# A change to a kernel

A Trainium2 kernel in Tile. Each change is traced through the code before it is run; then its result is given, and at the end why.

## The inputs

From the reference program:

~~~python
D_MODEL = 1024
BATCH = 1
SEQ = 1024
DEPTH = 2
CHUNK = 64
N_A = DEPTH // 2
N_B = DEPTH - N_A
GMLP_BLOCK = 128
GATE_DIM = 2 * D_MODEL
A_GROUPS = 8
A_GROUP_DIM = GATE_DIM // A_GROUPS
B_HEADS = 8
QK_NOPE = 128
QK_ROPE = 64
V_HEAD = 128
Q_LORA = 384
KV_LORA = 256
ROPE_THETA = 10000.0
Q_BLOCK = 128
D_FF = 4 * D_MODEL
EPS = 1e-6
kernel_name = "yoco_gmlp_mla_sqrelu_trunk"
_drawn_inputs = setup_inputs
def setup_inputs(seed: int = 0) -> dict:
    key = jax.random.key(seed)
    ks = jax.random.split(key, 24)
    def nrm(k, shape, fan_in, mult=1.0):
        return jax.random.normal(k, shape, jnp.float32) * (mult * fan_in ** -0.5)
    def gain(k, shape):
        return 1.0 + 0.05 * jax.random.normal(k, shape, jnp.float32)
    x = jax.random.normal(ks[0], (BATCH, SEQ, D_MODEL), jnp.float32)
    offset = jax.random.randint(ks[1], (BATCH, 1), 0, 4096, dtype=jnp.int32)
    positions = offset + jnp.arange(SEQ, dtype=jnp.int32)[None, :]
    return {
        "x": x,
        "positions": positions,
        "norm_mix_g": gain(ks[2], (DEPTH, D_MODEL)),
        "norm_mlp_g": gain(ks[3], (DEPTH, D_MODEL)),
        "a_w_in": nrm(ks[4], (N_A, D_MODEL, 2 * GATE_DIM), D_MODEL),
        "a_ln_v_g": gain(ks[5], (N_A, GATE_DIM)),
        "a_ln_v_b": 0.02 * jax.random.normal(ks[6], (N_A, GATE_DIM), jnp.float32),
        "a_w_s": nrm(ks[7], (N_A, A_GROUPS, GMLP_BLOCK, GMLP_BLOCK), GMLP_BLOCK, 0.5),
        "a_b_s": 1.0 + 0.1 * jax.random.normal(ks[8], (N_A, A_GROUPS, GMLP_BLOCK), jnp.float32),
        "a_w_out": nrm(ks[9], (N_A, GATE_DIM, D_MODEL), GATE_DIM),
        "b_w_q_a": nrm(ks[10], (N_B, D_MODEL, Q_LORA), D_MODEL),
        "b_q_norm_g": gain(ks[11], (N_B, Q_LORA)),
        "b_w_q_b": nrm(ks[12], (N_B, Q_LORA, B_HEADS * (QK_NOPE + QK_ROPE)), Q_LORA),
        "b_w_o": nrm(ks[13], (N_B, B_HEADS * V_HEAD, D_MODEL), B_HEADS * V_HEAD),
        "kv_src_norm_g": gain(ks[14], (D_MODEL,)),
        "kv_w_a": nrm(ks[15], (D_MODEL, KV_LORA + QK_ROPE), D_MODEL),
        "kv_a_norm_g": gain(ks[16], (KV_LORA,)),
        "kv_w_b": nrm(ks[17], (KV_LORA, B_HEADS * (QK_NOPE + V_HEAD)), KV_LORA),
        "mlp_w1": nrm(ks[18], (DEPTH, D_MODEL, D_FF), D_MODEL),
        "mlp_w2": nrm(ks[19], (DEPTH, D_FF, D_MODEL), D_FF, 0.5),
        "final_norm_g": gain(ks[20], (D_MODEL,)),
    }
def setup_inputs(seed=0):
    import zlib
    import numpy as np
    out = dict(_drawn_inputs(seed))
    spreads = {}
    factors = {'a_ln_v_g': 4.544,
     'a_ln_v_b': 8.0,
     'b_q_norm_g': 8.0,
     'kv_src_norm_g': 5.178,
     'kv_a_norm_g': 5.189}
    for name, (base, spread) in spreads.items():
        noise = np.random.default_rng([zlib.crc32(name.encode()), seed]).standard_normal(out[name].shape)
        drawn = base * np.exp(spread * noise) if base else spread * noise
        out[name] = __import__('jax').numpy.asarray(drawn.astype(out[name].dtype))
    for name, factor in factors.items():
        out[name] = (out[name] * factor).astype(out[name].dtype)
    return out
~~~

## The kernel

This version passes the check below.

~~~python
import math
from contextlib import ExitStack
import concourse.bass as bass
import concourse.tile as tile
from concourse import mybir
from concourse.masks import make_identity
from concourse._compat import with_exitstack
F32 = mybir.dt.float32
F32R = mybir.dt.float32r
I32 = mybir.dt.int32
BF16 = mybir.dt.bfloat16
AF = mybir.ActivationFunctionType
ALU = mybir.AluOpType
AX = mybir.AxisListType
PSUM = bass.MemoryType.PSUM
DRAM = bass.MemoryType.DRAM
P = 128
S = 1024
D = 1024
NT = S // P
NK = D // P
GATE = 2 * D
GROUPS = 8
BLK = 128
H = 8
DN = 128
DR = 64
DV = 128
QL = 384
KVL = 256
DFF = 4 * D
EPS = 1e-6
THETA = 10000.0
CHUNK = 64
NEG = -3.0e38
N_SLOT = 31
N_W = 6
N_WR = 4
N_ST = 4
N_T2 = 7
def _inv_2pi_pieces(n):
    import numpy as np
    from fractions import Fraction
    pi = Fraction(314159265358979323846264338327950288419716939937510, 10 ** 50)
    rest = 1 / (2 * pi)
    out = []
    for _ in range(n):
        e = math.floor(math.log2(abs(float(rest))))
        q = Fraction(2) ** (e - 11)
        v = round(rest / q) * q
        out.append(float(v))
        rest -= v
    return out
@with_exitstack
def trunk_kernel(ctx: ExitStack, tc: tile.TileContext, ins, out):
    nc = tc.nc
    cpool = ctx.enter_context(tc.tile_pool(name="cpool", bufs=1))
    act = ctx.enter_context(tc.tile_pool(name="act", bufs=N_SLOT))
    wp = ctx.enter_context(tc.tile_pool(name="wp", bufs=N_W))
    wrp = ctx.enter_context(tc.tile_pool(name="wrp", bufs=N_WR))
    stp = ctx.enter_context(tc.tile_pool(name="stp", bufs=N_ST))
    t2p = ctx.enter_context(tc.tile_pool(name="t2p", bufs=N_T2))
    dpool = ctx.enter_context(tc.tile_pool(name="dpool", bufs=1, space=DRAM))
    psp = ctx.enter_context(tc.tile_pool(name="psp", bufs=8, space=PSUM))
    uid = [0]
    def nm(s):
        uid[0] += 1
        return f"{s}{uid[0]}"
    def slot(shape, dt, name):
        return act.tile(shape, dt, tag="s", name=nm(name))
    def wslot(shape, dt, name):
        return wp.tile(shape, dt, tag="w", name=nm(name))
    def t2(shape, name, dt=F32):
        return t2p.tile(shape, dt, tag="t2", name=nm(name))
    def ps(name):
        return psp.tile([P, 512], F32, tag="ps", name=nm(name))
    def flat(ap):
        return ap.rearrange("p a b -> p (a b)")
    tmp = t2([P, 2, P], "tmp0")
    make_identity(nc, tmp[:, 0])
    identr = cpool.tile([P, P], F32R, name="identr")
    nc.vector.tensor_copy(identr, tmp[:, 0])
    nc.vector.memset(tmp[:, 1], 1.0)
    onesr = cpool.tile([P, P], F32R, name="onesr")
    nc.vector.tensor_copy(onesr, tmp[:, 1])
    ident = identr.bitcast(F32)
    ones = onesr.bitcast(F32)
    rows = [
        ("mix0", ins["norm_mix_g"][0], 8), ("mix1", ins["norm_mix_g"][1], 8),
        ("mlp0", ins["norm_mlp_g"][0], 8), ("mlp1", ins["norm_mlp_g"][1], 8),
        ("lng", ins["a_ln_v_g"][0], 16), ("lnb", ins["a_ln_v_b"][0], 16),
        ("final", ins["final_norm_g"], 8), ("src", ins["kv_src_norm_g"], 8),
        ("qn", ins["b_q_norm_g"][0], 3), ("kvn", ins["kv_a_norm_g"], 2),
    ]
    nrow = sum(n for _, _, n in rows)
    gT = cpool.tile([P, nrow], F32, name="gT")
    gcol = {}
    r0 = 0
    for name, ap, n in rows:
        gcol[name] = r0
        r0 += n
    def load_gains(part):
        grow = t2([nrow, P], "grow")
        n0 = n1 = gcol[part[0][0]]
        for name, ap, n in part:
            nc.scalar.dma_start(grow[n1 - n0:n1 - n0 + n, :], ap.rearrange("(r p) -> r p", p=P))
            n1 += n
        gps = ps("gps")
        nc.tensor.transpose(gps[:, :n1 - n0], grow[:n1 - n0], ident[:n1 - n0, :n1 - n0])
        nc.vector.tensor_copy(gT[:, n0:n1], gps[:, :n1 - n0])
    xin = ins["x"].rearrange("o (t p) d -> (o t) p d", p=P)
    xt = []
    for t in range(4, NT):
        xx = slot([P, D], F32, "x")
        nc.sync.dma_start(xx, xin[t])
        xt.append(xx)
    load_gains(rows[:1])
    def gain(name, k):
        c = gcol[name] + k
        return gT[:, c:c + 1]
    def rsqrt(dst, src, mult, n):
        xx = cpool.tile([P, 8], F32, tag="rs_x", bufs=2, name=nm("rsx"))[:, :n]
        ii = cpool.tile([P, 8], I32, tag="rs_i", bufs=2, name=nm("rsi"))[:, :n]
        aa = cpool.tile([P, 8], F32, tag="rs_a", bufs=2, name=nm("rsa"))[:, :n]
        yy = cpool.tile([P, 8], F32, tag="rs_y", bufs=2, name=nm("rsy"))[:, :n]
        nc.vector.tensor_scalar(xx, src, mult, EPS, op0=ALU.mult, op1=ALU.add)
        nc.vector.tensor_scalar(ii, xx.bitcast(I32), 1, None, op0=ALU.logical_shift_right)
        nc.vector.tensor_scalar(yy.bitcast(I32), ii, -1.0, float(0x5F3759DF), op0=ALU.mult, op1=ALU.add)
        for it in range(3):
            nc.vector.scalar_tensor_tensor(aa, yy, -0.5, xx, op0=ALU.mult, op1=ALU.mult)
            nc.vector.tensor_tensor(aa, aa, yy, op=ALU.mult)
            nc.vector.scalar_tensor_tensor(dst if it == 2 else yy, aa, 1.5, yy, op0=ALU.add, op1=ALU.mult)
    def tok_sums(ssq, j, name):
        p = ps(name)
        for t in range(4):
            nc.tensor.matmul(p[:, t:t + 1], lhsT=ssq[:, (4 * j + t) * P:(4 * j + t + 1) * P], rhs=ones[:, 0:1],
                             start=True, stop=True)
        return p[:, 0:4]
    def bcast_rows(dst, col, j):
        pp = ps("bcp")
        for t in range(4):
            dg = cpool.tile([P, P], F32, tag="dg", bufs=2, name=nm("dg"))
            nc.scalar.mul(dg, ident, col[:, 4 * j + t:4 * j + t + 1])
            nc.tensor.matmul(pp[:, t * P:(t + 1) * P], lhsT=ones, rhs=dg, start=True, stop=True)
        nc.scalar.copy(dst[:, j * 512:(j + 1) * 512], pp)
    def split(hi, lo, src, eng=nc.vector):
        nc.scalar.copy(hi, src)
        eng.tensor_tensor(lo, src, hi.bitcast(F32), op=ALU.subtract)
    def split_gain(hi, lo, src, g):
        nc.scalar.mul(hi, src, g)
        nc.vector.scalar_tensor_tensor(lo, src, g, hi.bitcast(F32), op0=ALU.mult, op1=ALU.subtract)
    PASSES = ((0, 0), (0, 1), (1, 0))
    def quarter(raw):
        q = []
        for r in raw:
            x = [slot([P, 2, 512], F32R, "xq") for _ in range(2)]
            split(flat(x[0]), flat(x[1]), flat(r))
            q += [[part[:, p] for part in x] for p in range(2)]
        return q
    def tsum(dst, a, b):
        for x, y, z in zip(dst, a, b):
            nc.vector.tensor_tensor(flat(x), flat(y), flat(z), op=ALU.subtract)
    def w_piece(src):
        w = wslot([P, 2, 4, P], F32R, "w")
        split(w[:, 0], w[:, 1], src)
        return w
    newest = [None]
    def prod(o, w, xq, first):
        for p in range(4):
            for ip, (wi, xi) in enumerate(PASSES):
                mm = nc.tensor.matmul(o, lhsT=w[:, wi, p, :], rhs=xq[p][xi],
                                      start=first and p == 0 and ip == 0, stop=p == 3 and ip == 2,
                                      skip_group_check=True)
        newest[0] = mm.ins
    def load_rows(src, k_par, csl, pool=None):
        shape = [P, 4, csl.stop - csl.start]
        r = slot(shape, F32, "wr") if pool == "s" else wrp.tile(shape, F32, tag="wr", name=nm("wr"))
        nc.sync.dma_start(r, src[k_par][:, :, csl])
        return r
    def by_parity(w):
        return w.rearrange("(p i q) c -> i q p c", i=2, q=P)
    class Resident:
        def __init__(self, raw, flip):
            self.raw, self.flip = raw, flip
            self.B, self.X = None, {}
        def __getitem__(self, n):
            f, raw = self.flip, self.raw
            if n not in self.X:
                if n in (1, 2, 3):
                    self.X[n] = quarter(raw[{1: (0, f), 2: (1, f), 3: (1, 1 - f)}[n]])
                    return self.X[n]
                if self.B is None:
                    self.B = {(a, b): raw[(a, b ^ f)] for a in range(2) for b in range(2)}
                B = self.B
                if n == 5:
                    T1 = [slot([P, 2, 512], F32, "T1") for _ in range(2)]
                    tsum(T1, B[0, 1], B[0, 0])
                    B[0, 0] = T1
                elif n == 6:
                    tsum(B[0, 0], B[1, 1], B[0, 0])
                elif n == 7:
                    tsum(B[0, 1], B[1, 1], B[0, 1])
                elif n == 4:
                    tsum(B[0, 0], B[1, 0], B[0, 0])
                self.X[n] = quarter(B[0, 1] if n == 7 else B[0, 0])
            return self.X[n]
    def pair_block(X, R, finish):
        lo, hi = slice(0, P), slice(P, 2 * P)
        a, c = ps("a"), ps("c")
        A11, A21, A12, A22 = R[0][:, :, lo], R[0][:, :, hi], R[1][:, :, lo], R[1][:, :, hi]
        w1 = w_piece(A11)
        S1 = stp.tile([P, 4, P], F32, tag="st", name=nm("S1"))
        nc.vector.tensor_tensor(S1, A21, A22, op=ALU.add)
        S2 = stp.tile([P, 4, P], F32, tag="st", name=nm("S2"))
        nc.vector.tensor_tensor(S2, S1, A11, op=ALU.subtract)
        nc.vector.tensor_tensor(A21, A11, A21, op=ALU.subtract)
        prod(a, w1, X[1], True)
        yield 1
        o11 = t2([P, 512], "o11")
        nc.scalar.copy(o11, a)
        prod(c, w_piece(S1), X[5], True)
        yield 5
        o22 = t2([P, 512], "o22")
        nc.scalar.copy(o22, c)
        w6 = w_piece(S2)
        nc.vector.tensor_tensor(S2, A12, S2, op=ALU.subtract)
        prod(a, w6, X[6], False)
        yield 6
        o12 = t2([P, 512], "o12")
        nc.scalar.copy(o12, a)
        prod(c, w_piece(S2), X[3], False)
        yield 3
        nc.vector.tensor_tensor(o12, c, o12, op=ALU.add)
        finish(0, 1, o12, False)
        prod(a, w_piece(A21), X[7], False)
        yield 7
        nc.vector.tensor_tensor(o22, a, o22, op=ALU.add)
        finish(1, 1, o22, False)
        b = ps("b")
        prod(b, w_piece(A12), X[2], True)
        yield 2
        nc.vector.tensor_tensor(o11, b, o11, op=ALU.add)
        finish(0, 0, o11, False)
        prod(a, w_piece(A22), X[4], False)
        yield 4
        finish(1, 0, a, True)
    def run(g):
        for _ in g:
            pass
    def scratch(n, name):
        return dpool.tile([n, 2, 2, 2, P, 2, 512], F32, name=name)
    h_d = [scratch(1, f"h_d{i}")[0] for i in range(4)]
    class Seven:
        def __init__(self, nch, flip, name):
            self.d = dpool.tile([nch, 7, 2, P, 2, 512], F32, name=name)
            self.flip = flip
            self.got = {}
        def store(self, n, f, t):
            nc.sync.dma_start(self.d[f // 4, n - 1, f % 4 // 2][:, f % 2], t)
        def put(self, f, i, j, t):
            b = j ^ self.flip
            B = self.got.setdefault(f, {})
            B[i, b] = t
            if (i, b) != (0, 1):
                self.store({(0, 0): 1, (1, 0): 2, (1, 1): 3}[i, b], f, t)
            def minus(n, x, y, into=None):
                t = t2([P, 512], f"T{n}") if into is None else into
                nc.vector.tensor_tensor(t, x, y, op=ALU.subtract)
                self.store(n, f, t)
                B[n] = t
            if 5 not in B and (0, 0) in B and (0, 1) in B:
                minus(5, B[0, 1], B[0, 0], B[0, 1] if 7 in B else None)
            if 7 not in B and (0, 1) in B and (1, 1) in B:
                minus(7, B[1, 1], B[0, 1], B[0, 1] if 5 in B else None)
            if 6 not in B and 5 in B and 7 in B:
                minus(6, B[1, 1], B[5], B[1, 1])
            if 4 not in B and 6 in B and (1, 0) in B:
                minus(4, B[1, 0], B[6])
            if 4 in B:
                del self.got[f]
    y_q = [Seven(4, 1, f"y_d{i}") for i in range(2)]
    g_q = Seven(2, 1, "g_d")
    o_q = Seven(1, 1, "o_d")
    NF = DR // 2
    cosT = cpool.tile([P, NT, NF], F32, name="cosT")
    sinT = cpool.tile([P, NT, NF], F32, name="sinT")
    def rope_tables():
        import numpy as np
        pos = t2([NT, 2, P], "pos")
        pos_i = pos[:, 0].bitcast(I32)
        nc.sync.dma_start(pos_i, ins["positions"].rearrange("o (t p) -> (o t) p", p=P))
        nc.vector.tensor_copy(pos[:, 1], pos_i)
        pps = ps("pps")
        nc.tensor.transpose(pps[:, :NT], pos[:, 1], ident[:NT, :NT])
        posT = cpool.tile([P, NT], F32, name="posT")
        nc.vector.tensor_copy(posT, pps[:, :NT])
        invf = (THETA ** (-np.arange(0, DR, 2) / float(DR))).astype(np.float32)
        fr = slot([P, 4, NT * NF], F32, "rope_f")
        i2 = slot([P, 4, NT * NF], F32R, "rope_i")
        it, rr = i2[:, 0:2].bitcast(I32), i2[:, 2]
        ang, lo, acc, f = (fr[:, i] for i in range(4))
        invt = cpool.tile([P, NF], F32, name="invt")
        for j in range(NF):
            nc.gpsimd.memset(invt[:, j:j + 1], float(invf[j]))
        yield
        for t in range(NT):
            nc.gpsimd.tensor_scalar(ang[:, t * NF:(t + 1) * NF], invt, posT[:, t:t + 1], None, op0=ALU.mult)
        yield
        nc.vector.tensor_copy(rr, ang)
        hi = rr.bitcast(F32)
        nc.vector.tensor_tensor(lo, ang, hi, op=ALU.subtract)
        pieces = _inv_2pi_pieces(5)
        first = True
        for a, ps_ in ((hi, pieces[:5]), (lo, pieces[:4])):
            for c in ps_:
                nc.vector.tensor_scalar(it[:, 0], a, c, None, op0=ALU.mult)
                nc.vector.scalar_tensor_tensor(acc if first else f, a, c, it[:, 0], op0=ALU.mult, op1=ALU.subtract)
                if not first:
                    nc.vector.tensor_tensor(acc, acc, f, op=ALU.add)
                first = False
                yield
        nc.vector.tensor_copy(it[:, 0], acc)
        nc.vector.tensor_tensor(acc, acc, it[:, 0], op=ALU.subtract)
        yield
        def wrap(u):
            nc.vector.scalar_tensor_tensor(u, u, 0.5, u, op0=ALU.is_gt, op1=ALU.subtract)
            nc.vector.scalar_tensor_tensor(u, u, 0.5, u, op0=ALU.is_gt, op1=ALU.subtract)
        wrap(acc)
        nc.vector.tensor_scalar(f, acc, 0.25, None, op0=ALU.add)
        wrap(f)
        yield
        nc.scalar.activation(flat(sinT), acc, AF.Sin, scale=2.0 * math.pi)
        nc.scalar.activation(flat(cosT), f, AF.Sin, scale=2.0 * math.pi)
    def rope(dst, src, t0, nt, nh, eng=nc.vector):
        c = cosT[:, t0:t0 + nt, :].unsqueeze(2).broadcast_to([P, nt, nh, NF])
        s = sinT[:, t0:t0 + nt, :].unsqueeze(2).broadcast_to([P, nt, nh, NF])
        x1, x2 = src[:, :, :, 0:NF], src[:, :, :, NF:DR]
        for (p1, p2, op, d) in ((x1, x2, ALU.subtract, dst[:, :, :, 0:NF]), (x2, x1, ALU.add, dst[:, :, :, NF:DR])):
            tt = t2([P, 2, nt, nh, NF], "rt")
            eng.tensor_tensor(tt[:, 0], p1, c, op=ALU.mult)
            eng.tensor_tensor(tt[:, 1], p2, s, op=ALU.mult)
            eng.tensor_tensor(d, tt[:, 0], tt[:, 1], op=op)
    ssx = cpool.tile([P, NT], F32, name="ssx")
    rx = cpool.tile([P, NT], F32, name="rx")
    rbc = cpool.tile([P, S], F32, tag="rbc", name="rbc_u")
    raw0 = {}
    def x_norm(j, xt):
        for t in range(4):
            junk = t2([P, D], "junk", BF16)
            nc.scalar.activation(junk, xt[t], AF.Square, accum_out=ssx[:, 4 * j + t:4 * j + t + 1])
        rsqrt(rx[:, 4 * j:4 * j + 4], ssx[:, 4 * j:4 * j + 4], 1.0 / D, 4)
        bcast_rows(rbc, rx, j)
    def x_half(j, xt):
        for i in range(2):
            raw0[i, j] = [slot([P, 2, 512], F32, "xr") for _ in range(2)]
            for pp in range(2):
                keep = slot([P, 2, 512], F32, "xk")
                for p2 in range(2):
                    k = 2 * (2 * pp + p2) + i
                    pt = ps("xtp")
                    for t in range(4):
                        nc.tensor.transpose(pt[:, t * P:(t + 1) * P], xt[t][:, k * P:(k + 1) * P], ident)
                    nc.vector.scalar_tensor_tensor(raw0[i, j][pp][:, p2], pt, gain("mix0", k),
                                                   rbc[:, j * 512:(j + 1) * 512], op0=ALU.mult, op1=ALU.mult)
                    nc.scalar.copy(keep[:, p2], pt)
                nc.sync.dma_start(h_d[0][i, j, pp], keep)
    w_in = by_parity(ins["a_w_in"][0])
    def v_rows(g2, m, a):
        c0 = GATE + g2 * 512 + m * 256
        return load_rows(w_in, a, slice(c0, c0 + 256))
    R_v = {(m, a): v_rows(0, m, a) for a, m in ((0, 0),)}
    xt2 = []
    for t in range(4):
        xx = slot([P, D], F32, "x")
        nc.sync.dma_start(xx, xin[t])
        xt2.append(xx)
    R_v.update({(m, a): v_rows(0, m, a) for a, m in ((1, 0), (0, 1), (1, 1))})
    x_norm(1, xt)
    x_half(1, xt)
    X0 = Resident(raw0, 1)
    X0[1], X0[2]
    x_norm(0, xt2)
    x_half(0, xt2)
    v_d = dpool.tile([GROUPS, 2, P, 4, 256], F32, name="v_d")
    stats = cpool.tile([P, NT, GROUPS, 6], F32, name="stats")
    for g2 in range(GROUPS // 2):
        R = R_v if g2 == 0 else {(m, a): v_rows(g2, m, a) for a, m in ((0, 0), (1, 0), (0, 1), (1, 1))}
        def tok_prod(o, src, xq, first):
            w = [wslot([P, 4, 256], F32R, "wv") for _ in range(2)]
            split(w[0], w[1], src)
            for t in range(4):
                oo = o[t // 2][:, (t % 2) * 256:(t % 2 + 1) * 256]
                for p in range(4):
                    for ip, (wi, xi) in enumerate(((0, 0), (1, 0), (0, 1))):
                        nc.tensor.matmul(oo, lhsT=xq[p][xi][:, t * P:(t + 1) * P], rhs=w[wi][:, p, :],
                                         start=first and t % 2 == 0 and p == 0 and ip == 0,
                                         stop=p == 3 and ip == 2, skip_group_check=True)
        def bank(ap):
            return ap.rearrange("p (a b) -> p a b", b=256)
        def v_out(V, m, j, psum=None):
            for q in range(2):
                dst = V[:, 2 * q:2 * q + 2]
                nc.scalar.activation(dst, dst if psum is None else bank(psum[q]), AF.Gelu)
                for t in (2 * q, 2 * q + 1):
                    nc.vector.bn_stats(stats[:, 4 * j + t, 2 * g2 + m, :], V[:, t, :])
            nc.sync.dma_start(v_d[2 * g2 + m, j], V)
        a = [ps("va") for _ in range(2)]
        tok_prod(a, R[0, 0], X0[1], True)
        V11 = slot([P, 4, 256], F32, "V")
        for q in range(2):
            nc.scalar.copy(V11[:, 2 * q:2 * q + 2], bank(a[q]))
        b = [ps("vb") for _ in range(2)]
        tok_prod(b, R[0, 1], X0[2], True)
        for q in range(2):
            nc.vector.tensor_tensor(V11[:, 2 * q:2 * q + 2], bank(b[q]), V11[:, 2 * q:2 * q + 2], op=ALU.add)
        v_out(V11, 0, 1)
        S1 = wslot([P, 4, 256], F32, "vS1")
        nc.vector.tensor_tensor(S1, R[1, 0], R[1, 1], op=ALU.add)
        c = [ps("vc") for _ in range(2)]
        tok_prod(c, S1, X0[5], True)
        V22 = slot([P, 4, 256], F32, "V")
        for q in range(2):
            nc.scalar.copy(V22[:, 2 * q:2 * q + 2], bank(c[q]))
        nc.vector.tensor_tensor(S1, S1, R[0, 0], op=ALU.subtract)
        tok_prod(a, S1, X0[6], False)
        V12 = slot([P, 4, 256], F32, "V")
        for q in range(2):
            nc.scalar.copy(V12[:, 2 * q:2 * q + 2], bank(a[q]))
        nc.vector.tensor_tensor(R[0, 0], R[0, 0], R[1, 0], op=ALU.subtract)
        tok_prod(a, R[0, 0], X0[7], False)
        for q in range(2):
            nc.vector.tensor_tensor(V22[:, 2 * q:2 * q + 2], bank(a[q]), V22[:, 2 * q:2 * q + 2], op=ALU.add)
        v_out(V22, 1, 0)
        tok_prod(a, R[1, 1], X0[4], False)
        v_out(slot([P, 4, 256], F32, "V"), 1, 1, a)
        nc.vector.tensor_tensor(S1, R[0, 1], S1, op=ALU.subtract)
        tok_prod(c, S1, X0[3], False)
        for q in range(2):
            nc.vector.tensor_tensor(V12[:, 2 * q:2 * q + 2], bank(c[q]), V12[:, 2 * q:2 * q + 2], op=ALU.add)
        v_out(V12, 0, 0)
        if g2 == 0:
            load_gains(rows[1:])
    mv = cpool.tile([P, NT, 2], F32, name="mv")
    for t in range(NT):
        nc.vector.bn_aggr(mv[:, t, :], stats[:, t].rearrange("p g s -> p (g s)"))
    rstd = cpool.tile([P, NT], F32, name="rstd")
    rsqrt(rstd, mv[:, :, 1], 1.0, NT)
    nbias = cpool.tile([P, NT], F32, name="nbias")
    nc.vector.scalar_tensor_tensor(nbias, mv[:, :, 0], -1.0, rstd, op0=ALU.mult, op1=ALU.mult)
    def spatial(g):
        wsb = cpool.tile([P, 2, P], F32, tag="wsb", bufs=2, name=nm("wsb"))
        nc.sync.dma_start(wsb[:, 0], ins["a_w_s"][0, g])
        nc.sync.dma_start(wsb[:, 1], ins["a_b_s"][0, g:g + 1].broadcast_to([P, BLK]))
        nc.vector.memset(wsb[0:CHUNK, 0, CHUNK:BLK], 0.0)
        wps = ps("wsp")
        nc.tensor.transpose(wps[:, 0:P], wsb[:, 0], ident)
        wsT = cpool.tile([P, 2, P], F32R, tag="wsT", bufs=2, name=nm("wsT"))
        split(wsT[:, 0], wsT[:, 1], wps[:, 0:P])
        for part in range(2):
            nc.tensor.matmul(wps[:, P:2 * P], lhsT=onesr, rhs=wsT[:, part], start=part == 0, stop=part == 1)
        B2 = cpool.tile([P, 2, P], F32, tag="B2", bufs=2, name=nm("B2"))
        for m in range(2):
            nc.vector.scalar_tensor_tensor(B2[:, m, :], wps[:, P:2 * P], gain("lnb", 2 * g + m), wsb[:, 1],
                                           op0=ALU.mult, op1=ALU.add)
        return wsT, B2
    spat = [spatial(0)]
    for g in range(GROUPS):
        R = [load_rows(w_in, a, slice(g * 256, (g + 1) * 256)) for a in range(2)]
        wsT, B2 = spat.pop(0)
        if g + 1 < GROUPS:
            spat.append(spatial(g + 1))
        V = {}
        for j in range(2):
            v = slot([P, 4, 256], F32, "V")
            nc.sync.dma_start(v, v_d[g, j])
            for t in range(4):
                nc.scalar.activation(v[:, t, :], v[:, t, :], AF.Identity, bias=nbias[:, 4 * j + t:4 * j + t + 1],
                                     scale=rstd[:, 4 * j + t:4 * j + t + 1])
            V[j] = [v]
        def gate(m, b, u, in_psum):
            j = b ^ 1
            src, u = u, t2([P, 512], "u") if in_psum else u
            nc.scalar.activation(u, src, AF.Gelu)
            if len(V[j]) == 1:
                V[j] += [wslot([P, 4, 256], F32R, "vh") for _ in range(2)]
                split(V[j][1], V[j][2], V[j][0])
            vh = V[j][1:]
            sv = t2([P, 4, P], "sv")
            for q in range(2):
                pv = ps("svp")
                for t in range(2):
                    for vi in range(2):
                        nc.tensor.matmul(pv[:, t * 256:(t + 1) * 256], lhsT=vh[vi][:, 2 * q + t, m * P:(m + 1) * P], rhs=flat(wsT),
                                         start=vi == 0, stop=vi == 1)
                pv = pv.rearrange("p (t w b) -> p t w b", t=2, w=2)
                sq = sv[:, 2 * q:2 * q + 2]
                nc.vector.scalar_tensor_tensor(sq, pv[:, :, 1], gain("lng", 2 * g + m),
                                               B2[:, m, :].unsqueeze(1).broadcast_to([P, 2, P]),
                                               op0=ALU.mult, op1=ALU.add)
                nc.vector.scalar_tensor_tensor(sq, pv[:, :, 0], gain("lng", 2 * g + m), sq, op0=ALU.mult, op1=ALU.add)
            nc.vector.tensor_tensor(u, u, flat(sv), op=ALU.mult)
            g_q.put(g, m, j, u)
        run(pair_block(X0, R, gate))
    GIVES = {1: ((0, 0),), 2: ((0, 0),), 5: ((1, 1), (0, 1)), 6: ((0, 1),), 7: ((1, 1),), 4: ((1, 0),), 3: ((0, 1),)}
    def down(acc, y, wsrc, hprev, hnext, after, order=(1, 2, 5, 3, 6, 7, 4), rpool=("s", None), last=None,
             halves=False):
        waiting = []
        nch, flip = y.d.shape[0], y.flip
        chained = order.index(3) == order.index(5) + 1
        gives = dict(GIVES)
        if chained:
            gives[5] = ((1, 1),)
        ends = {c: max((order.index(n), n) for n in gives if c in gives[n])[1] for c in ((0, 0), (0, 1), (1, 0), (1, 1))}
        def load_acc(i, b):
            j = b ^ flip
            acc[i, j] = [slot([P, 2, 512], F32, "acc") for _ in range(2)]
            for pp in range(2):
                nc.sync.dma_start(acc[i, j][pp], hprev[i, j, pp])
        def flush():
            while waiting:
                after(*waiting.pop(0))
        lo, hi = slice(0, P), slice(P, 2 * P)
        for ch in range(nch):
            wk = by_parity(wsrc[ch * 1024:(ch + 1) * 1024])
            R = {}
            def loadQ(n):
                q = []
                for pp in range(2):
                    r = slot([P, 2, 512], F32, "yr")
                    nc.sync.dma_start(r, y.d[ch, n - 1, pp])
                    q.append(r)
                return q
            def loadR(m, a):
                R[m, a] = load_rows(wk, a, slice(m * 256, (m + 1) * 256), rpool[a])
            Q = {order[0]: loadQ(order[0])}
            for m in range(4):
                loadR(m, 0)
                if ch == 0 and m == 1:
                    load_acc(0, 0)
            Q[order[1]] = loadQ(order[1])
            for m in range(4):
                loadR(m, 1)
            if ch == 0:
                yield
            a = [ps("da") for _ in range(4)]
            S, c = {}, {}
            def put(i, b, m, src, final):
                j = b ^ flip
                x = acc[i, j][m // 2][:, m % 2]
                flush()
                if final and ch == nch - 1:
                    hn = t2([P, 512], "hn")
                    nc.vector.tensor_tensor(hn, src, x, op=ALU.add)
                    if hnext is not None:
                        nc.scalar.dma_start(hnext[i, j, m // 2][:, m % 2], hn)
                    waiting.append((i, j, m, hn, x))
                else:
                    nc.vector.tensor_tensor(x, src, x, op=ALU.add)
            def piece(n, m):
                A11, A21, A12, A22 = R[m, 0][:, :, lo], R[m, 0][:, :, hi], R[m, 1][:, :, lo], R[m, 1][:, :, hi]
                if n == 5:
                    S[m] = stp.tile([P, 4, P], F32, tag="st", name=nm("S"))
                    nc.vector.tensor_tensor(S[m], A21, A22, op=ALU.add)
                    w = w_piece(S[m])
                    nc.vector.tensor_tensor(S[m], S[m], A11, op=ALU.subtract)
                    return w
                if n == 3:
                    nc.vector.tensor_tensor(A21, A11, A21, op=ALU.subtract)
                    nc.vector.tensor_tensor(A11, A12, S[m], op=ALU.subtract)
                return w_piece({1: A11, 2: A12, 3: A11, 4: A22, 6: S.get(m), 7: A21}[n])
            for at, n in enumerate(order):
                xq = quarter(Q.pop(n))
                if at + 2 < len(order):
                    Q[order[at + 2]] = loadQ(order[at + 2])
                if halves and ch == nch - 1 and at == len(order) - 1:
                    ws = [piece(n, m) for m in range(4)]
                    for half in range(2):
                        sl = slice(half * 256, (half + 1) * 256)
                        for m in range(4):
                            for p in range(4):
                                for ip, (wi, xi) in enumerate(PASSES):
                                    nc.tensor.matmul(a[m][:, sl], lhsT=ws[m][:, wi, p, :], rhs=xq[p][xi][:, sl],
                                                     start=False, stop=p == 3 and ip == 2, skip_group_check=True)
                            flush()
                            x = acc[1, flip][m // 2][:, m % 2, sl]
                            hn = t2([P, 256], "hn")
                            nc.vector.tensor_tensor(hn, a[m][:, sl], x, op=ALU.add)
                            waiting.append((1, flip, m, hn, x, half))
                    break
                for m in range(4):
                    w = piece(n, m)
                    if n in (1, 6, 7, 4):
                        o = a[m]
                    elif n == 3 and chained:
                        o = c[m]
                    else:
                        o = c[m] = ps("dc")
                    prod(o, w, xq, n in (1, 2, 5) or (n == 3 and not chained))
                    for i, b in gives[n]:
                        put(i, b, m, o, ends[i, b] == n)
                    if last is not None and ch == nch - 1 and at == len(order) - 1 and m == 1:
                        last()
                yield
                if ch == 0 and at == 0:
                    load_acc(1, 1)
                    load_acc(0, 1)
                    load_acc(1, 0)
        flush()
    def squares(ssq, i, j, p, hn):
        sl = slice(j * 512, (j + 1) * 512)
        if (i, p) == (0, 0):
            nc.scalar.activation(ssq[:, sl], hn, AF.Square)
        else:
            sq = t2([P, 512], "sq")
            nc.scalar.activation(sq, hn, AF.Square)
            nc.gpsimd.tensor_tensor(ssq[:, sl], ssq[:, sl], sq, op=ALU.add)
    def collector(gname):
        ssq = cpool.tile([P, S], F32, tag="ssq", name=nm("ssq"))
        order = {}
        def after(i, j, p, hn, x):
            if gname is None:
                nc.scalar.copy(x, hn)
            else:
                nc.scalar.mul(x, hn, gain(gname, 2 * p + i))
            first = order.setdefault(j, (i, p))
            squares(ssq, *((0, j, 0) if first == (i, p) else (1, j, 1)), hn)
        return ssq, after
    class Factors:
        def __init__(self, ssq):
            self.ssq = ssq
            self.r = cpool.tile([P, NT], F32, tag="r", bufs=1, name=nm("r"))
            self.rb = cpool.tile([P, S], F32, tag="rbc", name=nm("rbc"))
        def sums(self, q):
            rsqrt(self.r[:, 4 * q:4 * q + 4], tok_sums(self.ssq, q, "tsum"), 1.0 / D, 4)
        def bcast(self, q):
            bcast_rows(self.rb, self.r, q)
    ssq1, after1 = collector("mlp0")
    fac1 = Factors(ssq1)
    raw1 = {}
    run(down(raw1, g_q, ins["a_w_out"][0], h_d[0], h_d[1], after1))
    def mlp(l, raw, fac, hprev, hnext, after, acc, between=iter(()), last=None, halves=False):
        w1 = by_parity(ins["mlp_w1"][l])
        X = Resident(raw, 1)
        rb = fac.rb
        def block(f):
            R = [load_rows(w1, a, slice(f * 256, (f + 1) * 256)) for a in range(2)]
            def relu2(m, b, z, in_psum):
                if f > 1:
                    next(between, None)
                j = b ^ 1
                rj = rb[:, j * 512:(j + 1) * 512]
                y = t2([P, 512], "y") if in_psum else z
                nc.vector.scalar_tensor_tensor(y, z, 0.0, rj, op0=ALU.max, op1=ALU.mult)
                nc.scalar.activation(y, y, AF.Square)
                y_q[l].put(f, m, j, y)
            return pair_block(X, R, relu2)
        pair = block(0), block(1)
        for _ in range(7):
            n = [next(g) for g in pair][0]
            with tc.issue_after(newest[0]):
                if n in (1, 6):
                    fac.sums(n // 6)
                if n in (3, 2):
                    fac.bcast(3 - n)
        for g in pair:
            run(g)
        for f in range(2, DFF // 256):
            run(block(f))
        run(down(acc, y_q[l], ins["mlp_w2"][l], hprev, hnext, after, last=last, halves=halves))
    rh = cpool.tile([P, NT], F32, name="rh")
    X2, raw2 = {}, {}
    class Latent:
        def __init__(self, wsrc, gname, cols, nlat, gn, tag, place):
            self.cols, self.nlat, self.gn, self.tag = cols, nlat, gn, tag
            self.wt = []
            for k in range(NK):
                r = t2([P, cols], tag + "wr")
                nc.sync.dma_start(r, wsrc[k * P:(k + 1) * P, :])
                w = {"wr": lambda: wrp.tile([P, 2, cols], F32R, tag="wr", name=nm("wl")),
                     "w": lambda: wslot([P, 2, cols], F32R, "wl"),
                     "s": lambda: slot([P, 2, cols], F32R, "wl")}[place[k]]()
                split_gain(w[:, 0], w[:, 1], r, gain(gname, k))
                self.wt.append(w)
            self.ss = cpool.tile([P, NT], F32, name=tag + "ss")
            self.rl = cpool.tile([P, NT], F32, name=tag + "rl")
            self.raw = {}
            self.T = [[None, None] for _ in range(nlat // P)]
        def rows(self, j, then=None):
            cols, nlat = self.cols, self.nlat
            for tt in range(4):
                t = 4 * j + tt
                if tt % 2 == 0:
                    self.raw[t // 2] = slot([P, 2, cols], F32, self.tag + "raw")
                o = ps("lps")[:, :cols]
                for k in range(NK):
                    for ip, (wi, xi) in enumerate(((0, 0), (1, 0), (0, 1))):
                        nc.tensor.matmul(o, lhsT=X2[k % 2, j][k // 2][xi][:, tt * P:(tt + 1) * P],
                                         rhs=self.wt[k][:, wi, :],
                                         start=k == 0 and ip == 0, stop=k == NK - 1 and ip == 2)
                if tt == 0 and then is not None:
                    then()
                rr = self.raw[t // 2][:, t % 2, :]
                nc.scalar.mul(rr, o, rh[:, t:t + 1])
                junk = t2([P, QL], "junk")
                nc.scalar.activation(junk[:, :nlat], rr[:, :nlat], AF.Square, accum_out=self.ss[:, t:t + 1])
        def normalise(self, j):
            nlat = self.nlat
            rsqrt(self.rl[:, 4 * j:4 * j + 4], self.ss[:, 4 * j:4 * j + 4], 1.0 / nlat, 4)
            for t in range(4 * j, 4 * j + 4):
                rr = self.raw[t // 2][:, t % 2, :nlat]
                nc.vector.tensor_scalar(rr, rr, self.rl[:, t:t + 1], None, op0=ALU.mult)
        def turn(self, j):
            for k in range(self.nlat // P):
                pt = ps("ltp")
                for t in range(4):
                    tb = 4 * j + t
                    nc.tensor.transpose(pt[:, t * P:(t + 1) * P], self.raw[tb // 2][:, tb % 2, k * P:(k + 1) * P], ident)
                self.T[k][j] = x = slot([P, 2, 512], F32R, self.tag + "T")
                split_gain(x[:, 0], x[:, 1], pt, gain(self.gn, k))
    kpe = []
    def rope_key(raw, j):
        kr = t2([P, 4, 1, DR], "kr")
        for q in range(2):
            rope(kr[:, 2 * q:2 * q + 2], raw[2 * j + q][:, :, KVL:KVL + DR].unsqueeze(2), 4 * j + 2 * q, 2, 1)
        kh = t2([P, 4, 2, DR], "kh", F32R)
        kl = t2([P, 4, 2, DR], "kl", F32R)
        for d in range(2):
            nc.vector.tensor_copy(kh[:, :, d, :], kr[:, :, 0, :])
            nc.vector.tensor_tensor(kl[:, :, d, :], kr[:, :, 0, :], kh[:, :, d, :].bitcast(F32), op=ALU.subtract)
        return kh, kl
    def rope_key_T(kx):
        kp = slot([P, 2, 512], F32R, "kpe")
        for part in range(2):
            pt = ps("kpt")
            for i in range(4):
                nc.tensor.transpose(pt[:, i * P:(i + 1) * P].bitcast(F32R), flat(kx[part][:, i]), identr)
            nc.vector.tensor_copy(kp[:, part], pt)
        kpe.append(kp)
    wqb = ins["b_w_q_b"][0].rearrange("(k p) (h c) -> p k h c", p=P, c=DN + DR)
    wkvb = ins["kv_w_b"].rearrange("(k p) (h c) -> p k h c", p=P, c=DN + DV)
    class RopeQueries:
        def __init__(self, hh, eng):
            self.eng = eng
            wa, wb = wslot([P, 2, 2, 4 * DR], F32R, "wqp"), wslot([P, 2, 2, 4 * DR], F32R, "wqp")
            self.w = [wa[:, 0], wa[:, 1], wb[:, 0]]
            for k in range(3):
                r = t2([P, 4, DR], "wqr")
                nc.sync.dma_start(r, wqb[:, k, 4 * hh:4 * hh + 4, DN:DN + DR])
                split(self.w[k][:, 0], self.w[k][:, 1], flat(r))
            self.out = [slot([P, S], F32R, "qpe") for _ in range(4)]
        def rotate(self, j):
            self.qq = []
            for q in range(2):
                o = ps("qpps")
                for t2_ in range(2):
                    t = 2 * q + t2_
                    for k in range(3):
                        for ip, (wi, xi) in enumerate(((0, 0), (1, 0), (0, 1))):
                            nc.tensor.matmul(o[:, t2_ * 256:(t2_ + 1) * 256], lhsT=cqT[k][j][:, xi, t * P:(t + 1) * P],
                                             rhs=self.w[k][:, wi, :], start=k == 0 and ip == 0, stop=k == 2 and ip == 2)
                qs = t2([P, 2, 4, DR], "qs")
                nc.scalar.copy(qs, o.rearrange("p (a b c) -> p a b c", a=2, b=4))
                rot = t2([P, 2, 4, DR], "rot")
                rope(rot, qs, 4 * j + 2 * q, 2, 4, self.eng[q])
                qx = slot([P, 2, 4, 2, DR], F32R, "qx")
                for t2_ in range(2):
                    split(qx[:, t2_, :, 0, :], qx[:, t2_, :, 1, :], rot[:, t2_], nc.gpsimd)
                self.qq.append(qx)
        def turn(self, j):
            for h in range(4):
                pt = ps("qpt")
                for t in range(4):
                    nc.tensor.transpose(pt[:, t * P:(t + 1) * P].bitcast(F32R), flat(self.qq[t // 2][:, t % 2, h]), identr)
                nc.vector.tensor_copy(self.out[h][:, j * 512:(j + 1) * 512], pt)
    def small_w(src, shape, name):
        r = t2(shape, name + "r")
        nc.sync.dma_start(r, src)
        w = stp.tile([shape[0], 2] + shape[1:], F32R, tag="st", name=nm(name))
        split(w[:, 0], w[:, 1], r)
        return [w[:, 0], w[:, 1]]
    def project(w, T, name):
        res = []
        for j in range(2):
            o = ps(name + "p")
            for k in range(len(T)):
                for ip, (wi, xi) in enumerate(PASSES):
                    nc.tensor.matmul(o, lhsT=w[wi][:, k, :], rhs=T[k][j][:, xi, :],
                                     start=k == 0 and ip == 0, stop=k == len(T) - 1 and ip == 2)
            x = slot([P, 2, 512], F32R, name)
            split(x[:, 0], x[:, 1], o)
            res.append(x)
        return res
    def values_w(hp):
        return [small_w(wkvb[:, k, 2 * hp:2 * hp + 2, DN:DN + DV], [P, 2, DV], "wv") for k in range(2)]
    def values(wv):
        vt = []
        for tp in range(NT // 2):
            o = ps("vvps")
            for i in range(2):
                t = 2 * tp + i
                for k in range(2):
                    for ip, (wi, xi) in enumerate(((0, 0), (1, 0), (0, 1))):
                        nc.tensor.matmul(o[:, i * 256:(i + 1) * 256],
                                         lhsT=ckvT[k][t // 4][:, xi, (t % 4) * P:(t % 4 + 1) * P], rhs=flat(wv[k][wi]),
                                         start=k == 0 and ip == 0, stop=k == 1 and ip == 2)
            v = slot([P, 2, 2, 2 * DV], F32R, "vt")
            split(v[:, 0], v[:, 1], o.rearrange("p (a b) -> p a b", b=256))
            vt.append(v)
        return vt
    def keys_w(h):
        return small_w(wkvb[:, :, h, 0:DN], [P, 2, DN], "wk")
    def queries_w(h):
        r = t2([P, 3, DN], "wqr")
        nc.sync.dma_start(r, wqb[:, :, h, 0:DN])
        if h == 0:
            w = wslot([P, 2, 3, DN], F32R, "wq")
            w = [w[:, 0], w[:, 1]]
        else:
            w = [stp.tile([P, 3, DN], F32R, tag="st", name=nm("wq")) for _ in range(2)]
        split(w[0], w[1], r)
        return w
    scale = float(DN + DR) ** -0.5
    def scores(h, jp, prob, half):
        kt, qt, qh = kts[h], qts[h], qpe[h]
        for i in (2 * jp + half,):
            nk = (i + 1) * P
            chunks = [(c, min(512, nk - c * 512)) for c in range((nk + 511) // 512)]
            sc = [ps("sc") for _ in chunks]
            ti = slice((i % 4) * P, (i % 4 + 1) * P)
            qp = qh[:, i * P:(i + 1) * P]
            ql = qt[i // 4]
            ops = [(ql[:, 0, ti], kt, 0), (ql[:, 0, ti], kt, 1), (ql[:, 1, ti], kt, 0), (qp, kpe, 0), (qp, kpe, 1)]
            for c, n in chunks:
                for io, (lh, kk, part) in enumerate(ops):
                    nc.tensor.matmul(sc[c][:, 0:n], lhsT=lh, rhs=kk[c][:, part, 0:n],
                                     start=io == 0, stop=io == len(ops) - 1)
            c, n = chunks[-1]
            nc.vector.memset(sc[c][0:CHUNK, n - CHUNK:n], NEG)
            mx = cpool.tile([P, 8], F32, tag="mx", bufs=6, name=nm("mx"))
            for c, n in chunks:
                nc.vector.tensor_reduce(mx[:, c:c + 1], sc[c][:, 0:n], axis=AX.X, op=ALU.max)
            if len(chunks) > 1:
                nc.vector.tensor_tensor(mx[:, 0:1], mx[:, 0:1], mx[:, 1:2], op=ALU.max)
            nc.vector.tensor_scalar(mx[:, 2:3], mx[:, 0:1], -scale, None, op0=ALU.mult)
            pr = wrp.tile([P, S], F32, tag="wr", name=nm("prob"))
            for c, n in chunks:
                nc.scalar.activation(pr[:, c * 512:c * 512 + n], sc[c][:, 0:n], AF.Exp, bias=mx[:, 2:3], scale=scale,
                                     accum_out=mx[:, 3 + c:4 + c])
            if len(chunks) > 1:
                nc.vector.tensor_tensor(mx[:, 3:4], mx[:, 3:4], mx[:, 4:5], op=ALU.add)
            nc.vector.reciprocal(mx[:, 5:6], mx[:, 3:4])
            nc.vector.tensor_scalar(pr[:, :nk], pr[:, :nk], mx[:, 5:6], None, op0=ALU.mult)
            prob.append(pr)
    ofs = {}
    def turn(jp, prob):
        PT = []
        for g in range(jp + 1):
            pt = ps("ptp")
            blocks = [(0, 0), (0, 1), (1, 0), (1, 1)] if g < jp else [(0, 0), (0, 1), (1, 1)]
            for n, (b, ii) in enumerate(blocks):
                kb = 2 * g + b
                nc.tensor.transpose(pt[:, n * P:(n + 1) * P], prob[ii][:, kb * P:(kb + 1) * P], ident)
            n = len(blocks) * P
            x = wslot([P, 2, 512], F32R, "PT")
            split(x[:, 0, :n], x[:, 1, :n], pt[:, :n])
            PT.append(x)
        return PT
    def mix(h, jp, PT):
        vt = vts[h // 2]
        nkb = 2 * jp + 2
        vsl = slice((h % 2) * DV, (h % 2 + 1) * DV)
        po = ps("po")
        for kb in range(nkb):
            q0 = P if kb == nkb - 1 else 0
            c0 = 256 * (kb % 2)
            for ip, (vi, pi) in enumerate(PASSES):
                nc.tensor.matmul(po[:, q0:256], lhsT=vt[kb // 2][:, vi, kb % 2, vsl],
                                 rhs=PT[kb // 2][:, pi, c0:c0 + 256 - q0],
                                 start=(kb == 0 and ip == 0), stop=(kb == nkb - 1 and ip == 2))
        if (h, jp // 2) not in ofs:
            ofs[h, jp // 2] = [t2([P, 512], "of"), 0]
        of = ofs[h, jp // 2]
        nc.scalar.copy(of[0][:, (jp % 2) * 256:(jp % 2 + 1) * 256], po[:, :256])
        of[1] += 1
        if of[1] == 2:
            o_q.put(h // 2, h % 2, jp // 2, of[0])
    kts, qts, vts, qpe = {}, {}, {}, []
    ssq2, after2 = collector(None)
    L = {}
    def first_half():
        for i in range(2):
            X2[i, 0] = quarter(raw2[i, 0])
        L["kv"] = Latent(ins["kv_w_a"], "src", KVL + DR, KVL, "kvn", "kv", ["s"] * 8)
    mlp(0, raw1, fac1, h_d[1], h_d[2], after2, raw2, rope_tables(), first_half)
    def factors(j):
        rsqrt(rh[:, 4 * j:4 * j + 4], tok_sums(ssq2, j, "sums2"), 1.0 / D, 4)
    kv = L["kv"]
    lq = Latent(ins["b_w_q_a"][0], "mix1", QL, QL, "qn", "q", ["w"] * 4 + ["wr"] * 4)
    kv.rows(0, lambda: factors(0))
    for i in range(2):
        X2[i, 1] = quarter(raw2[i, 1])
    lq.rows(0)
    kx = rope_key(kv.raw, 0)
    kv.normalise(0)
    kv.rows(1, lambda: factors(1))
    rope_key_T(kx)
    kv.turn(0)
    lq.normalise(0)
    kx = rope_key(kv.raw, 1)
    kv.normalise(1)
    ckvT, cqT = kv.T, lq.T
    wv, wk, wk1 = values_w(0), keys_w(0), keys_w(1)
    lq.rows(1)
    rope_key_T(kx)
    kv.turn(1)
    lq.turn(0)
    lq.normalise(1)
    vts[0] = values(wv)
    kts[0] = project(wk, ckvT, "kt")
    rq = RopeQueries(0, (nc.vector, nc.vector))
    wq = queries_w(0)
    lq.turn(1)
    qpe += rq.out
    rq.rotate(0)
    kts[1] = project(wk1, ckvT, "kt")
    qts[0] = project(wq, cqT, "qt")
    rq.turn(0)
    steps = [(h, jp) for h in range(H) for jp in range(NT // 2)]
    prob = {st: [] for st in steps}
    scores(*steps[0], prob[steps[0]], 0)
    scores(*steps[0], prob[steps[0]], 1)
    rq.rotate(1)
    raw3 = {}
    w = {}
    ssq3, after3 = collector("mlp1")
    fac3 = Factors(ssq3)
    w_o = down(raw3, o_q, ins["b_w_o"][0], h_d[2], h_d[3], after3, (1, 5, 3, 6, 7, 2, 4), ("s", "s"))
    for n, (h, jp) in enumerate(steps):
        at = n % 4
        nxt = steps[n + 1] if n + 1 < len(steps) else None
        if n == 28:
            next(w_o)
        if nxt is None:
            next(w_o)
        if at == 3:
            PT = turn(jp, prob.pop((h, jp)))
        if nxt:
            scores(*nxt, prob[nxt], 0)
        if at < 3:
            PT = turn(jp, prob.pop((h, jp)))
        if nxt:
            scores(*nxt, prob[nxt], 1)
        mix(h, jp, PT)
        if n == 0:
            rq.turn(1)
        if h + 1 < H:
            if at == 0:
                if h > 0:
                    kts[h + 1] = project(w["k"], ckvT, "kt")
                w["q"] = queries_w(h + 1)
                if h % 2 == 1:
                    w["v"] = values_w(h // 2 + 1)
            elif at == 1:
                if h % 2 == 1:
                    vts[h // 2 + 1] = values(w["v"])
            elif at == 2:
                qts[h + 1] = project(w["q"], cqT, "qt")
            elif h + 2 < H:
                w["k"] = keys_w(h + 2)
        if h == 1 and at == 3:
            rq = RopeQueries(1, (nc.gpsimd, nc.gpsimd))
            qpe += rq.out
            rq.rotate(0)
        elif h == 2 and at == 1:
            rq.turn(0)
        elif h == 2 and at == 3:
            rq.rotate(1)
        elif h == 3 and at == 0:
            rq.turn(1)
    run(w_o)
    ot = {}
    ssq4 = cpool.tile([P, S], F32, tag="ssq", name="ssq4")
    rf4 = cpool.tile([P, NT], F32, name="rf4")
    count = [0, 0]
    def final_out(j, t0, nt, sums):
        rj = rf4[:, 4 * j + t0:4 * j + t0 + nt]
        rsqrt(rj, sums, 1.0 / D, nt)
        od = out[0].rearrange("(j t q) d -> j q t d", j=2, q=P)
        for p in range(4):
            for t in range(nt):
                o = ot[p, j][:, t0 + t, :]
                if t % 2 == 0:
                    nc.vector.tensor_scalar(o, o, rj[:, t:t + 1], None, op0=ALU.mult)
                else:
                    nc.scalar.mul(o, o, rj[:, t:t + 1])
            nc.sync.dma_start(od[j][:, t0:t0 + nt, p * 256:(p + 1) * 256], ot[p, j][:, t0:t0 + nt])
    def after4(i, j, p, hn, x, half=None):
        nc.scalar.mul(x, hn, gain("final", 2 * p + i))
        t0, nt = (0, 4) if half is None else (2 * half, 2)
        if half is None:
            squares(ssq4, *((0, j, 0) if count[j] == 0 else (1, j, 1)), hn)
        else:
            sq = t2([P, 256], "sq")
            nc.scalar.activation(sq, hn, AF.Square)
            s4 = ssq4[:, j * 512 + half * 256:j * 512 + (half + 1) * 256]
            (nc.vector if p == 3 else nc.gpsimd).tensor_tensor(s4, s4, sq, op=ALU.add)
        pt = ps("fin")
        for t in range(nt):
            nc.tensor.transpose(pt[:, t * P:(t + 1) * P], x[:, t * P:(t + 1) * P], ident)
        if (p, j) not in ot:
            ot[p, j] = slot([P, 4, 256], F32, "ot")
        nc.vector.tensor_copy(ot[p, j][:, t0:t0 + nt, i * P:(i + 1) * P],
                              pt[:, :nt * P].rearrange("p (a b) -> p a b", b=P))
        count[j] += 1
        if half is None and count[j] == NK:
            final_out(j, 0, 4, tok_sums(ssq4, j, "sums4"))
        elif half is not None and p == 3:
            sums = ps("sums4")
            for t in range(2):
                tb = 4 * j + t0 + t
                nc.tensor.matmul(sums[:, t:t + 1], lhsT=ssq4[:, tb * P:(tb + 1) * P], rhs=ones[:, 0:1],
                                 start=True, stop=True)
            final_out(j, t0, nt, sums[:, 0:2])
    mlp(1, raw3, fac3, h_d[3], None, after4, {}, halves=True)
_INS = ["x", "positions", "norm_mix_g", "norm_mlp_g", "a_w_in", "a_ln_v_g", "a_ln_v_b", "a_w_s",
        "a_b_s", "a_w_out", "b_w_q_a", "b_q_norm_g", "b_w_q_b", "b_w_o", "kv_src_norm_g", "kv_w_a",
        "kv_a_norm_g", "kv_w_b", "mlp_w1", "mlp_w2", "final_norm_g"]
def kernel(**inputs):
    import numpy as np
    import concourse.bacc as bacc
    from concourse.bass_utils import run_bass_kernel_spmd
    nc = bacc.Bacc("TRN2", target_bir_lowering=False, num_devices=1)
    arrays, aps = {}, {}
    for name in _INS:
        a = np.ascontiguousarray(inputs[name])
        arrays[f"in_{name}_dram"] = a
        aps[name] = nc.dram_tensor(f"in_{name}_dram", a.shape, mybir.dt.from_np(a.dtype), kind="ExternalInput").ap()
    out = nc.dram_tensor("out_0_dram", (1, S, D), F32, kind="ExternalOutput").ap()
    with tile.TileContext(nc, schedule_with_timeline_sim=True) as tc:
        trunk_kernel(tc, aps, out)
    r = run_bass_kernel_spmd(nc, [arrays], core_ids=[0])
    return r.results[0]["out_0_dram"]
~~~

## The check

Each version is built for the chip and then run in the instruction-level simulator with its race detector on. The run must end, and the outputs must be finite and agree with the reference within bounds. A version can fail by a data race, a semaphore race, a deadlock, NaN or inf, wrong values, a read of memory that it has not written, or a refusal by the build. The simulator fills memory that was never written with NaN and refuses most reads of bytes that still belong to an earlier tile. Tile gives a tile its slot at its first write; tiles of one tag take their slots in the order in which the code first writes them, while other ready work may be reordered; a deadlock over slots is found when the kernel is built.

## Change 1, to the kernel above

~~~diff
--- before.py
+++ after.py
@@ -34,8 +34,8 @@
 CHUNK = 64
 NEG = -3.0e38
 N_SLOT = 31
-N_W = 6
-N_WR = 4
+N_W = 5
+N_WR = 5
 N_ST = 4
 N_T2 = 7
 def _inv_2pi_pieces(n):
~~~

### Trace

1. The diff has one hunk of two lines. `N_W = 6` becomes 5, so pool `wp`, tag "w", loses a slot. `N_WR = 4` becomes 5, so pool `wrp`, tag "wr", gains one. No shape, index, PSUM bank or instruction changes.

2. Space. Tag "w" is sized by `[P, 2, 4, P]`, `[P, 4, 256]`, `[P, 2, 2, 4 * DR]` and PT's `[P, 2, 512]`, each 4096 bytes per partition; `wl` and `wq` are 3072. Tag "wr" is sized by `load_rows` with 256 columns, 4*256*4 = 4096, and by `prob`, `[P, S]`, also 4096. The pools go from 6+4 to 5+5 slots, so the total stays at 40960 bytes.

3. Tag "wr" with five slots. Every order of first writes that fits four slots fits five. The remaining risk is a circular wait over "w".

4. V phase. `S1` holds one slot from product 5 to product 3, and each `tok_prod` takes two. Slots are 1+2, with two left for the next pair. A pair dies with its own matmuls, which need no later "w" tile.

5. Gate phase. `w_piece` takes one per product. `gate` adds two `vh` for j=0 at product 3 and two for j=1 at product 2. The j=0 pair is last read in the finish of product 7, which precedes the j=1 pair. Even with both pairs held, 4+1 = 5.

6. `down` and the MLP. Each piece is read by the `prod` that follows it. The `halves` branch builds `ws` for four m before any matmul: four slots, under five; older pieces are freed by earlier products.

7. Latent queries. `["w"] * 4 + ["wr"] * 4` holds four "w" slots until `lq.rows(1)`. Between creation and that call, `values_w` and `keys_w` use `stp` and t2, and `turn` uses "s", so no other "w" tile is asked for. Then `RopeQueries(0)` needs `wa` and `wb` with one slot free: `wb` waits for an `lq.wt` tile to be released by `lq.rows(1)`. Those matmuls and their `junk` t2 tiles stand earlier in the code than the `wqr` tiles, so nothing they need is held behind `wb`.

8. First attention steps. `rq.rotate(1)` runs before the loop, freeing `wa` and `wb`; `wq` is freed by `project(wq, cqT, "qt")`. PT needs jp+1 slots: 1, 2, 3, 4.

9. Second rope set. At h=1, at=3, after `mix` with four PT, `wa` and `wb` are requested: one slot is free, the other comes from that earlier `mix`. At h=2 they stay live until `rq.rotate(1)` at at=3. At at=2 the count is 2+3 = 5. At at=3 it is 2+4 = 6, above five. Does PT[3] wait for ever?

10. Slots hold `wa`, `wb`, PT[0], PT[1], PT[2]. PT[0] is released by the `mix` matmuls for kb=0 and 1, which read only `PT[kb // 2]` = PT[0], `vt` and `po`. They come later in the code but do not depend on PT[3], and ready work may be reordered past the stalled split. Do they need something held behind PT[3]?

11. PSUM order there is four `ptp`, two `sc` (step h=3, jp=0: nk=128 and 256, one chunk each), then `po`. `ptp` 0 to 2 are freed by their splits; `ptp` 3 stays. Live: ptp3, two sc, po, four of eight. The transposes into ptp3 need no "w" slot. `scores` needs `kts[3]` and `qts[3]`, projected at at=0 and at=2, and `qpe[3]`. Its two `prob` tiles with the current two are four of five "wr". `vts[1]` dates from h=1. So `po` starts, kb=0 and 1 run, PT[0] is released and PT[3] takes its slot; kb=6 and 7 finish the group later in the same bank. There is no cycle.

12. Last step. At n=31 `next(w_o)` uses four `w_piece` tiles, each freed by its own `prod`, before the four PT. `wa` and `wb` are gone. Four fit.

13. Data safety. Reusing PT[0]'s slot for PT[3] puts a write after reads of an earlier tile; Tile's release waits for all accessors of PT[0], and its semaphores order the reuse. Values do not depend on slot numbers.

14. Weighing. Space is equal, "wr" is looser, and the riskiest place is PT[3] at h=2, at=3, six tiles over five slots. It is closed by `lhsT=vt[kb // 2][:, vi, kb % 2, vsl]` with `rhs=PT[kb // 2]`, which frees PT[0] without PT[3]. Residual doubt is whether the scheduler reaches those matmuls past the stall. The forecast is a pass, perhaps with a short stall there.

Verdict before the run: it passes the check (chance of passing: 81 in 100).

### Result

The version passed the check.

## Why change 1 passed

A near version deadlocked:

~~~text
DeadlockException: Deadlock detected!
Tile wr15_129 (needed by I-130, InstDMACopy from kernel.py::178) is waiting for a slot of tag 'wr' of pool 'wrp' (bufs=3); all of that tag's slots are held by wr13_125, wr14_127, wr8_115.
Tile wsb270_2413 (needed by I-2414, InstDMACopy from kernel.py::452) is waiting for a slot of tag 'wsb' of pool 'cpool' (bufs=2); all of that tag's slots are held by wsb222_2152, wsb228_2170.
If the tiles on a line above must be live at the same time, raise bufs= for their tag or give some of them another tag.
  line 1039, in kernel: with tile.TileContext(nc, schedule_with_timeline_sim=True) as tc:
~~~

From that version to this one:

~~~diff
--- before.py
+++ after.py
@@ -35,6 +35,6 @@
 NEG = -3.0e38
 N_SLOT = 31
-N_W = 7
-N_WR = 3
+N_W = 5
+N_WR = 5
 N_ST = 4
 N_T2 = 7
~~~

The place where the near version broke is the V phase. `R_v` loads `R[0, 0]`, then `R[0, 1]`, `R[1, 0]` and `R[1, 1]`, all from tag "wr". `S1` needs `R[1, 0]` and `R[1, 1]` together, while `R[0, 0]` is still due in `nc.vector.tensor_tensor(R[0, 0], R[0, 0], R[1, 0], op=ALU.subtract)` and `R[0, 1]` in `nc.vector.tensor_tensor(S1, R[0, 1], S1, op=ALU.subtract)`. Four tiles must be live at once; `N_WR = 5` holds them.

The near version had `N_WR = 3`. Its message shows wr8_115, wr13_125 and wr14_127 holding all three slots while wr15_129 waits. The numbers that `nm` counts up in code order, 8, 13, 14 and 15, make these `R[0, 0]`, `R[0, 1]`, `R[1, 0]` and the missing `R[1, 1]`. None of the three can be released before the fourth is read. The wsb270_2413 line is likely a consequence. The build stopped, so no program existed.

On tag "w", five slots suffice: at h=2, at=3, PT[3] is a sixth tile beside `wa`, `wb` and PT[0] to PT[2], but the `mix` matmuls for kb=0 and 1 read only PT[0] and free it.

The deciding rule, that tiles live together need as many slots, is stated by the message; the counts come from the code.

On a chip. No chip run of this version is shown, and a pass in the simulator leaves that open.

The trace in hindsight. Step 3 decided "wr": four slots had passed, so five do. It did not name the four `R_v` tiles that already need four slots. Steps 9 to 11 decided "w": 2 + 4 = 6 tiles over five slots, eased by PT[0]. Recounted, 10 slots of 4096 bytes give 40960, and nkb = 8 at jp=3. Step 7 leaves out `wq`, which also needs a "w" slot, but the earlier `lq.rows(1)` frees it too. The result settles the doubt in step 14, whether the build's scheduler gets past the PT[3] stall; the exact order it took is not printed.

To carry over. When slots move from one tag to another, count for each tag the tiles that must be live before the first can be released, and where the count exceeds the slots, find an earlier tile whose readers need nothing from the waiting one.
